# Software-pipelining the expert pairs on the tensor engine: gather moved between halves of the down projection, b_down staged in the activation buffer, two more slot pairs of single weight loads

A Trainium2 kernel in raw Bass, reviewed for correctness before it was run.

## The reference

~~~python
import jax, jax.numpy as jnp
from jax import lax
import numpy as np
D_MODEL = 1024
BATCH = 1
SEQ = 256
DEPTH = 1
CHUNK = 64
N_MEM = 256
EPS = 1e-6
ROPE_THETA = 10000.0
RET_HEADS = 4
RET_DK = 64
RET_DV = 128
SWA_HEADS = 4
SWA_KV_HEADS = 2
SWA_DH = 64
SWA_WINDOW = 128
SWA_WIN_CHUNKS = SWA_WINDOW // CHUNK
MEM_HEADS = 4
MEM_DH = 64
N_EXPERTS = 32
TOP_K = 4
D_EXPERT = D_MODEL
SWIGLU_LIMIT = 7.0
SWIGLU_ALPHA = 1.702
MOE_BLOCK = 256
RET_QK_W = RET_HEADS * RET_DK
RET_V_W = RET_HEADS * RET_DV
SWA_Q_W = SWA_HEADS * SWA_DH
SWA_KV_W = SWA_KV_HEADS * SWA_DH
MEM_Q_W = MEM_HEADS * MEM_DH
MEM_KV_W = 2 * MEM_HEADS * MEM_DH
MIX_WIDTH = RET_V_W + SWA_Q_W + MEM_Q_W
IN_SPLITS = (RET_QK_W, RET_QK_W, RET_V_W, RET_V_W, SWA_Q_W, SWA_KV_W, SWA_KV_W, MEM_Q_W)
IN_WIDTH = RET_QK_W * 2 + RET_V_W * 2 + SWA_Q_W + SWA_KV_W * 2 + MEM_Q_W
kernel_name = "hybrid_retention_swa_memory_moe_block"
def rms_norm(x, g):
    xf = x.astype(jnp.float32)
    y = xf * lax.rsqrt(jnp.mean(xf * xf, axis=-1, keepdims=True) + EPS)
    return (y * g.astype(jnp.float32)).astype(x.dtype)
def rope_tables(positions, dim):
    inv = ROPE_THETA ** (-jnp.arange(0, dim, 2, dtype=jnp.float32) / dim)
    ang = positions.astype(jnp.float32)[..., None] * inv
    return jnp.cos(ang), jnp.sin(ang)
def apply_rope(x, cos, sin):
    x1, x2 = jnp.split(x.astype(jnp.float32), 2, axis=-1)
    c = cos[:, :, None, :]
    s = sin[:, :, None, :]
    return jnp.concatenate([x1 * c - x2 * s, x2 * c + x1 * s], axis=-1).astype(x.dtype)
def retention(q, k, v, g, positions):
    B, S = q.shape[0], q.shape[1]
    nc = S // CHUNK
    f32 = jnp.float32
    cos, sin = rope_tables(positions, RET_DK)
    q = apply_rope(q, cos, sin).astype(f32)
    k = apply_rope(k, cos, sin).astype(f32) * (RET_DK ** -0.5)
    log_gamma = jnp.log1p(-(2.0 ** (-5.0 - jnp.arange(RET_HEADS, dtype=f32))))
    idx = jnp.arange(CHUNK, dtype=f32)
    intra = jnp.exp(log_gamma[:, None, None] * jnp.abs(idx[:, None] - idx[None, :]))
    q_dec = jnp.exp(log_gamma[:, None] * (idx + 1.0)[None, :]).T
    k_dec = jnp.exp(log_gamma[:, None] * (CHUNK - 1.0 - idx)[None, :]).T
    chunk_dec = jnp.exp(log_gamma * CHUNK)
    qc = q.reshape(B, nc, CHUNK, RET_HEADS, RET_DK)
    kc = k.reshape(B, nc, CHUNK, RET_HEADS, RET_DK)
    vc = v.astype(f32).reshape(B, nc, CHUNK, RET_HEADS, RET_DV)
    scores = jnp.einsum('bnihd,bnjhd->bnhij', qc, kc) * intra
    o_intra = jnp.einsum('bnhij,bnjhe->bnihe', scores, vc)
    kv = jnp.einsum('bnjhd,bnjhe->bnhde', kc * k_dec[None, None, :, :, None], vc)
    def step(state, kv_n):
        return state * chunk_dec[None, :, None, None] + kv_n, state
    _, prev = lax.scan(step, jnp.zeros((B, RET_HEADS, RET_DK, RET_DV), f32), jnp.moveaxis(kv, 1, 0))
    prev = jnp.moveaxis(prev, 0, 1)
    o_inter = jnp.einsum('bnihd,bnhde->bnihe', qc * q_dec[None, None, :, :, None], prev)
    o = (o_intra + o_inter).reshape(B, S, RET_HEADS, RET_DV)
    o = o * lax.rsqrt(jnp.mean(o * o, axis=-1, keepdims=True) + EPS)
    o = jax.nn.silu(g.astype(f32)) * o
    return o.reshape(B, S, RET_V_W).astype(v.dtype)
def sliding_window_attention(q, k, v, q_gain, k_gain, sinks, positions):
    B, S = q.shape[0], q.shape[1]
    nc = S // CHUNK
    grp = SWA_HEADS // SWA_KV_HEADS
    f32 = jnp.float32
    cos, sin = rope_tables(positions, SWA_DH)
    q = apply_rope(rms_norm(q, q_gain), cos, sin)
    k = apply_rope(rms_norm(k, k_gain), cos, sin)
    qc = q.astype(f32).reshape(B, nc, CHUNK, SWA_KV_HEADS, grp, SWA_DH)
    kc = k.astype(f32).reshape(B, nc, CHUNK, SWA_KV_HEADS, SWA_DH)
    vc = v.astype(f32).reshape(B, nc, CHUNK, SWA_KV_HEADS, SWA_DH)
    pad = SWA_WIN_CHUNKS - 1
    pw = ((0, 0), (pad, 0), (0, 0), (0, 0), (0, 0))
    kp = jnp.pad(kc, pw)
    vp = jnp.pad(vc, pw)
    kb = jnp.concatenate([kp[:, w:w + nc] for w in range(SWA_WIN_CHUNKS)], axis=2)
    vb = jnp.concatenate([vp[:, w:w + nc] for w in range(SWA_WIN_CHUNKS)], axis=2)
    logits = jnp.einsum('bnihgd,bnjhd->bnhgij', qc, kb) * (SWA_DH ** -0.5)
    key_chunk = (jnp.arange(nc)[:, None] - pad
                 + (jnp.arange(SWA_WIN_CHUNKS * CHUNK) // CHUNK)[None, :])
    valid = key_chunk >= 0
    logits = jnp.where(valid[None, :, None, None, None, :], logits, -jnp.inf)
    sink = sinks.astype(f32).reshape(SWA_KV_HEADS, grp)[None, None, :, :, None, None]
    m = jnp.maximum(jnp.max(logits, axis=-1, keepdims=True), sink)
    p = jnp.exp(logits - m)
    attn = p / (jnp.sum(p, axis=-1, keepdims=True) + jnp.exp(sink - m))
    o = jnp.einsum('bnhgij,bnjhd->bnihgd', attn, vb)
    return o.reshape(B, S, SWA_Q_W).astype(v.dtype)
def memory_attention(q, mk, mv, q_gain, k_gain):
    B, S = q.shape[0], q.shape[1]
    f32 = jnp.float32
    qn = rms_norm(q, q_gain).astype(f32)
    kn = rms_norm(mk, k_gain).astype(f32)
    logits = jnp.einsum('bshd,bmhd->bhsm', qn, kn) * (MEM_DH ** -0.5)
    attn = jax.nn.softmax(logits, axis=-1)
    o = jnp.einsum('bhsm,bmhd->bshd', attn, mv.astype(f32))
    return o.reshape(B, S, MEM_Q_W).astype(mv.dtype)
def moe_ffn(h, w_router, b_router, w_up, b_up, w_down, b_down):
    B, S, D = h.shape
    T = B * S
    TK = T * TOP_K
    ht = h.reshape(T, D)
    logits = (ht @ w_router + b_router).astype(jnp.float32)
    top_val, top_idx = lax.top_k(logits, TOP_K)
    gates = jax.nn.softmax(top_val, axis=-1)
    flat_e = top_idx.reshape(TK).astype(jnp.int32)
    flat_t = jnp.arange(TK, dtype=jnp.int32) // TOP_K
    flat_g = gates.reshape(TK)
    order = jnp.argsort(flat_e)
    se = flat_e[order]
    counts = jnp.zeros((N_EXPERTS,), jnp.int32).at[flat_e].add(1)
    starts = jnp.cumsum(counts) - counts
    padded = ((counts + MOE_BLOCK - 1) // MOE_BLOCK) * MOE_BLOCK
    pad_ends = jnp.cumsum(padded)
    pad_starts = pad_ends - padded
    dest = pad_starts[se] + (jnp.arange(TK, dtype=jnp.int32) - starts[se])
    n_rows = ((TK + MOE_BLOCK - 1) // MOE_BLOCK) * MOE_BLOCK + N_EXPERTS * MOE_BLOCK
    n_blocks = n_rows // MOE_BLOCK
    row_tok = jnp.full((n_rows,), T, jnp.int32).at[dest].set(flat_t[order])
    row_gate = jnp.zeros((n_rows,), jnp.float32).at[dest].set(flat_g[order])
    block_e = jnp.minimum(
        jnp.searchsorted(pad_ends, jnp.arange(n_blocks, dtype=jnp.int32) * MOE_BLOCK, side='right'),
        N_EXPERTS - 1).astype(jnp.int32)
    h_pad = jnp.concatenate([ht, jnp.zeros((1, D), ht.dtype)], axis=0)
    def expert_block(args):
        e, tok, gate = args
        xb = h_pad[tok]
        hu = xb @ w_up[e] + b_up[e]
        x_glu, x_lin = jnp.split(hu, 2, axis=-1)
        x_glu = jnp.minimum(x_glu, SWIGLU_LIMIT)
        x_lin = jnp.clip(x_lin, -SWIGLU_LIMIT, SWIGLU_LIMIT)
        act = x_glu * jax.nn.sigmoid(SWIGLU_ALPHA * x_glu) * (x_lin + 1.0)
        y = act @ w_down[e] + b_down[e]
        return y * gate[:, None].astype(y.dtype)
    y = lax.map(expert_block, (block_e, row_tok.reshape(n_blocks, MOE_BLOCK),
                               row_gate.reshape(n_blocks, MOE_BLOCK)))
    out = jax.ops.segment_sum(y.reshape(n_rows, D), row_tok, num_segments=T + 1)[:T]
    return out.reshape(B, S, D).astype(h.dtype)
def setup_inputs(seed: int = 0) -> dict:
    key = jax.random.key(seed)
    ks = jax.random.split(key, 24)
    f32 = jnp.float32
    nrm = lambda k, shape, s: jax.random.normal(k, shape, f32) * s
    gain = lambda k, shape: 1.0 + 0.02 * jax.random.normal(k, shape, f32)
    x = jax.random.normal(ks[0], (BATCH, SEQ, D_MODEL), f32)
    mem = jax.random.normal(ks[1], (BATCH, N_MEM, D_MODEL), f32)
    offsets = jax.random.randint(ks[2], (BATCH, 1), 0, 64, dtype=jnp.int32) * CHUNK
    positions = (offsets + jnp.arange(SEQ, dtype=jnp.int32)[None, :]).astype(jnp.int32)
    return {
        "x": x,
        "mem": mem,
        "positions": positions,
        "g_mix": gain(ks[3], (DEPTH, D_MODEL)),
        "g_mem": gain(ks[4], (DEPTH, D_MODEL)),
        "w_in": nrm(ks[5], (DEPTH, D_MODEL, IN_WIDTH), D_MODEL ** -0.5),
        "w_mem_kv": nrm(ks[6], (DEPTH, D_MODEL, MEM_KV_W), D_MODEL ** -0.5),
        "swa_q_gain": gain(ks[7], (DEPTH, SWA_DH)),
        "swa_k_gain": gain(ks[8], (DEPTH, SWA_DH)),
        "swa_sinks": nrm(ks[9], (DEPTH, SWA_HEADS), 0.5),
        "mem_q_gain": gain(ks[10], (DEPTH, MEM_DH)),
        "mem_k_gain": gain(ks[11], (DEPTH, MEM_DH)),
        "w_out": nrm(ks[12], (DEPTH, MIX_WIDTH, D_MODEL), MIX_WIDTH ** -0.5),
        "g_ffn": gain(ks[13], (DEPTH, D_MODEL)),
        "w_router": nrm(ks[14], (DEPTH, D_MODEL, N_EXPERTS), D_MODEL ** -0.5),
        "b_router": nrm(ks[15], (DEPTH, N_EXPERTS), 0.01),
        "w_up": nrm(ks[16], (DEPTH, N_EXPERTS, D_MODEL, 2 * D_EXPERT), D_MODEL ** -0.5),
        "b_up": nrm(ks[17], (DEPTH, N_EXPERTS, 2 * D_EXPERT), 0.01),
        "w_down": nrm(ks[18], (DEPTH, N_EXPERTS, D_EXPERT, D_MODEL), D_EXPERT ** -0.5),
        "b_down": nrm(ks[19], (DEPTH, N_EXPERTS, D_MODEL), 0.01),
    }
def reference(x, mem, positions, g_mix, g_mem, w_in, w_mem_kv, swa_q_gain, swa_k_gain, swa_sinks,
              mem_q_gain, mem_k_gain, w_out, g_ffn, w_router, b_router, w_up, b_up, w_down, b_down):
    B, S = x.shape[0], x.shape[1]
    split_at = []
    acc = 0
    for w in IN_SPLITS[:-1]:
        acc += w
        split_at.append(acc)
    for l in range(DEPTH):
        h = rms_norm(x, g_mix[l])
        proj = h @ w_in[l]
        rq, rk, rv, rg, sq, sk, sv, mq = jnp.split(proj, split_at, axis=-1)
        mkv = rms_norm(mem, g_mem[l]) @ w_mem_kv[l]
        mk, mv = jnp.split(mkv, 2, axis=-1)
        n_mem = mem.shape[1]
        o_ret = retention(rq.reshape(B, S, RET_HEADS, RET_DK), rk.reshape(B, S, RET_HEADS, RET_DK),
                          rv.reshape(B, S, RET_HEADS, RET_DV), rg.reshape(B, S, RET_HEADS, RET_DV),
                          positions)
        o_swa = sliding_window_attention(sq.reshape(B, S, SWA_HEADS, SWA_DH),
                                         sk.reshape(B, S, SWA_KV_HEADS, SWA_DH),
                                         sv.reshape(B, S, SWA_KV_HEADS, SWA_DH),
                                         swa_q_gain[l], swa_k_gain[l], swa_sinks[l], positions)
        o_mem = memory_attention(mq.reshape(B, S, MEM_HEADS, MEM_DH),
                                 mk.reshape(B, n_mem, MEM_HEADS, MEM_DH),
                                 mv.reshape(B, n_mem, MEM_HEADS, MEM_DH),
                                 mem_q_gain[l], mem_k_gain[l])
        x = x + jnp.concatenate([o_ret, o_swa, o_mem], axis=-1) @ w_out[l]
        x = x + moe_ffn(rms_norm(x, g_ffn[l]), w_router[l], b_router[l], w_up[l], b_up[l],
                        w_down[l], b_down[l])
    return x
_drawn_inputs = setup_inputs
def setup_inputs(seed=0):
    import zlib
    import numpy as np
    out = dict(_drawn_inputs(seed))
    spreads = {}
    factors = {'g_mem': 7.977,
     'swa_q_gain': 19.191,
     'swa_k_gain': 27.685,
     'swa_sinks': 8.0,
     'mem_q_gain': 6.196,
     'mem_k_gain': 5.577,
     'b_up': 36.727,
     'b_down': 42.49,
     'g_ffn': 4.505,
     'b_router': 7.242}
    for name, (base, spread) in spreads.items():
        noise = np.random.default_rng([zlib.crc32(name.encode()), seed]).standard_normal(out[name].shape)
        drawn = base * np.exp(spread * noise) if base else spread * noise
        out[name] = __import__('jax').numpy.asarray(drawn.astype(out[name].dtype))
    for name, factor in factors.items():
        out[name] = (out[name] * factor).astype(out[name].dtype)
    return out
~~~

## The kernel before

This version passed the check below.

Parts that the change does not touch are left out, as marked.

~~~python
from contextlib import ExitStack
import numpy as np
import concourse.bass as bass
from concourse import mybir
P = 128
CHUNK = 64
EPS = 1e-6
ROPE_THETA = 10000.0
RET_HEADS, RET_DV = 4, 128
SWA_HEADS, SWA_KV_HEADS = 4, 2
MEM_HEADS = 4
DH = 64
TOP_K = 4
LIMIT = 7.0
ALPHA = 1.702
SCALE = DH ** -0.5
MASKED = -1e30
FAR = 1e9
GONE = 3.0e38
SLOTS = 64
RING = 12
SLOT_COLS = 4096
# ... lines 23 to 25 left out
ALU = mybir.AluOpType
ACT = mybir.ActivationFunctionType
AX_X = mybir.AxisListType.X
TWO_PI_HI = 6.28125
TWO_PI_MID = float(np.float32(np.round((2 * np.pi - TWO_PI_HI) * 2.0 ** 20) / 2.0 ** 20))
TWO_PI_LO = float(np.float32(2 * np.pi - TWO_PI_HI - TWO_PI_MID))
ROUND = 12582912.0
PI = float(np.float32(np.pi)) - 2.0 ** -22
CONST_WIDTHS = {"ident": P, "iota": SLOTS, "half": 2, "row": 18, "before": P, "inv": DH // 2, "band": 6, "dist": 3 * P}
CONST_AT = {}
CONST_COLS = 0
# ... lines 37 to 39 left out
KEPT_CONSTS, EARLY_CONSTS = CONST_AT["row"][1], CONST_AT["before"][1]
ROW_WIDTHS = {"swa_q": DH, "swa_k": DH, "mem_q": DH, "mem_k": DH, "sinks": SWA_HEADS, "b_router": 32}
ROW_AT = {}
ROW_COLS = 0
# ... lines 44 to 71 left out
def layer_kernel(nc, x, mem, x_turned, mem_turned, positions, w_mq, w_in, w_mem_kv, small_params, w_out_rows, w_router, w_moe, b_up,
                 b_down, constants, out):
    _, S, D = x.shape
    E = w_router.shape[2]
    F = b_up.shape[2] // 2
    TILES = S // P
    KD = D // P
    KF = F // P
    PAIRS = E // 2
    BLOCKS = S // SLOTS
    N = 512
    MQ_BANKS = RV_BANKS = RET_O_BANKS = (2, 7)
    MIXED_BANKS = (0, 1, 3, 4)
    HEAD_BANKS = (5, 6, 0, 1)
    RET_BANKS = (2, 7, 3, 4)
    H2_BANKS, H2_LAST = (2, 7, 5, 6), 3
    ROUTE_BANKS = (2, 5)
    FIRST_GATHER_BANKS, GATHER_BANKS = (6, 7), (1, 3)
    DOWN_BANKS, TURN_BANKS, BACK_BANK = (0, 2), (0, 1), 2
    RESULT_BANKS = (4, 5, 6, 7)
    assert (S, D, F, E) == (256, 1024, 1024, P // 4) and mem.shape[1] == S
    MIX_CHUNKS = 8
    UP_CHUNKS = KD
    DOWN_CHUNKS = KF // 2
    PAIR_CHUNKS = UP_CHUNKS + DOWN_CHUNKS
    TWOS = PAIR_CHUNKS // 2
    assert RING == PAIR_CHUNKS
    FIRST_ORDER = (0, 1, 4, 5, 2, 3, 6, 7, 8, 9, 10, 11)
    SECOND_PIECES = {0: (0, 1, 2, 4), 1: (0, 2, 4), 4: (0, 2, 4), 5: (0, 2, 4)}
    SINGLES, LATE_SLOT = 10, 10
    TWO_LOADS = [int(sum(1 + (j == LATE_SLOT) + (len(SECOND_PIECES[j]) - 1 if j in SECOND_PIECES else 1 if j < SINGLES else 0.5)
                         for j in (2 * d, 2 * d + 1))) for d in range(TWOS)]
    FIRST_PIECES = (0, 1, 2, 4, 6, KD)
    GAIN_COLS = 3 * KD
    FILLING = 8
    with ExitStack() as ctx:
        def sb(name, shape, dt=F32):
            return ctx.enter_context(nc.sbuf_tensor(name, shape, dt))
        def sem(name):
            return ctx.enter_context(nc.semaphore(name))
        psum = ctx.enter_context(nc.psum_tensor("psum", [P, 8, N], F32))
# ... lines 113 to 227 left out
        swa_w_in = [sem(f"swa_w_in{i}") for i in range(len(FIRST_PIECES) - 1)]
        bup_in, bdown_in, out_written = sem("bup_in"), sem("bdown_in"), sem("out_written")
        w_mq_in, w_mem_in = sem("w_mq_in"), sem("w_mem_in")
        w_group_in, w_out_in = [sem(f"w_group_in{n}") for n in range(3)], [sem(f"w_out_in{n}") for n in range(2)]
# ... lines 232 to 235 left out
        half_used = sem("half_used")
        slot_used = sem("slot_used")
        dve_step, pool_step = sem("dve_step"), sem("pool_step")
        squares = {n: sem(f"squares_{n}") for n in ("mem", "x", "mk", "mq", "swa", "ret", "ffn")}
# ... lines 240 to 270 left out
        sel_ready, gated_ready, whose_ready = sem("sel_ready"), sem("gated_ready"), sem("whose_ready")
        biased, gathered, xt_ready = sem("biased"), sem("gathered"), sem("xt_ready")
        glu_ready, lin1_ready = sem("glu_ready"), sem("lin1_ready")
        sig_ready, act_ready = sem("sig_ready"), sem("act_ready")
        up_done = sem("up_done")
        up_read = sem("up_read")
        gatesT_ready, bdown_used = sem("gatesT_ready"), sem("bdown_used")
        gated_turned, back_ready = sem("gated_turned"), sem("back_ready")
        act_turned, actT_ready = sem("act_turned"), sem("actT_ready")
        y_half = sem("y_half")
        down_half, y_ready, combined, y_added = sem("down_half"), sem("y_ready"), sem("combined"), sem("y_added")
        def pair_used(q):
            return q * PAIR_CHUNKS + (MIX_CHUNKS + PAIR_CHUNKS)
        block = ctx.enter_context(nc.Block())
        def overflowing(eng):
            eng.wait_ge(count_ready, 1)
            return eng.value_load(count_i[0:1, 0:1], min_val=0, max_val=S) > SLOTS
        def further_blocks(eng, pair):
            with eng.Fori(0, BLOCKS - 1) as b:
                with eng.Fori(0, PAIRS) as p:
                    pair(b * PAIRS + p, p)
        def x_piece(i):
            return slice((KD - FIRST_PIECES[i + 1]) * S, (KD - FIRST_PIECES[i]) * S + (0 if i else GAIN_COLS))
        @block.sync
        def _(sp):
# ... lines 296 to 319 left out
            def first_chunk(j):
                sp.dma_start(slots[j], chunk(j)).then_inc(two_in[j // 2], 16)
            sp.wait_ge(slot_used, 3)
            for n in range(2):
                sp.dma_start(w_out[n], w_out_rows[n]).then_inc(w_out_in[n], 16)
            sp.wait_ge(squares["mem"], TILES)
            first_chunk(0)
            for j in range(1, 4):
                sp.wait_ge(slot_used, 3 + j)
                first_chunk(j)
            sp.wait_ge(memP_turned, MEM_HEADS)
# ... lines 331 to 338 left out
            first_chunk(8)
            sp.wait_ge(slot_used, MIX_CHUNKS - 1)
            first_chunk(9)
            for i, part in enumerate((slice(SLOT_COLS // 2, SLOT_COLS), slice(0, SLOT_COLS // 2))):
# ... lines 343 to 349 left out
            def wait_used(q, j):
                sp.wait_ge(slot_used, q * PAIR_CHUNKS + (MIX_CHUNKS - PAIR_CHUNKS + j + 1))
            def credit(d):
                for arrived in (odd_in[d],) if d < TWOS - 1 else (tenth_half_in, *quarters_in):
                    sp.sem_inc(arrived, 16)
            def second_pair():
# ... lines 356 to 369 left out
                for d in range(TWOS):
                    credit(d)
            def pair(q, p, single=0):
                for d in range(TWOS):
                    if d < single:
                        for i, done in enumerate((two_in[d], odd_in[d])):
                            wait_used(q, 2 * d + i)
# ... lines 377 to 381 left out
            def pair_before_last():
                q = PAIRS - 2
                for d in range(TWOS - 1):
                    wait_used(q, 2 * d + 1)
# ... lines 386 to 392 left out
            def last_pair():
                q = PAIRS - 1
                for j in range(PAIR_CHUNKS):
                    wait_used(q, j)
                    src = chunk(q * PAIR_CHUNKS + j)
                    if j == PAIR_CHUNKS - 2:
                        arrived = two_in[j // 2], tenth_half_in
                    elif j == PAIR_CHUNKS - 1:
                        arrived = quarters_in
                    else:
                        arrived = (odd_in if j % 2 else two_in)[j // 2],
                    size = SLOT_COLS // len(arrived)
                    for k, done in enumerate(arrived):
                        part = slice(k * size, (k + 1) * size)
                        sp.dma_start(slots[j][:, part], src[:, part]).then_inc(done, 16)
            def store_result():
                for n in range(2):
                    for t in range(TILES):
                        sp.wait_ge(y_added, 2 * n + t + 1)
                        sp.dma_start(out[0, t * P:(t + 1) * P, n * N:(n + 1) * N], xy[:, t, n * N:(n + 1) * N]
                                     ).then_inc(out_written, 16)
            second_pair()
            pair(2, 2, single=3)
            pair(3, 3, single=1)
            with sp.Fori(4, PAIRS - 2) as q:
                pair(q, q)
            pair_before_last()
            last_pair()
            with sp.If(overflowing(sp)):
                further_blocks(sp, lambda r, p: pair(r + PAIRS, p))
                store_result()
            with sp.Else():
                store_result()
            sp.wait_ge(out_written, 16 * 4)
        @block.gpsimd
        def _(pool):
            count = [0]
            def step(ins):
                count[0] += 1
# ... lines 432 to 457 left out
        def _(act):
# ... lines 459 to 563 left out
                spare = XT_cols[:, t * N:(t + 1) * N]
                nc.scalar.activation(spare, xy[:, t, n * N:(n + 1) * N], ACT.Square, accum_out=ss_half[:, c:c + 1]
                                     ).then_inc(squares["ffn"], 1)
            square_half(0)
            square_half(1)
            for t in range(TILES):
                square_half(2 + t)
                act.wait_ge(top_ready, t + 1)
                nc.scalar.activation(powers[:, t], logits[:, t], ACT.Exp, bias=top_neg[:, t:t + 1])
                nc.scalar.activation(top_g[:, t], top_v[:, t, 0:TOP_K], ACT.Exp, bias=top_neg[:, t:t + 1],
                                     accum_out=top_sum[:, t:t + 1]).then_inc(top_exp, 1)
            act.wait_ge(gates_turned, 1)
            nc.scalar.activation(gatesT[0:E], psum[0:E, 4, 0:256].rearrange("p (t n) -> p t n", t=TILES), ACT.Copy
                                 ).then_inc(gatesT_ready, 1)
            def pair(q, bdown=False):
                for i in range(2):
                    act.wait_ge(glu_ready, 2 * q + (i + 1))
                    nc.scalar.activation(sig, glu, ACT.Sigmoid, scale=ALPHA).then_inc(sig_ready, 1)
                    if i == 0:
                        act.wait_ge(gated_turned, q + 1)
                        nc.scalar.activation(back, psum[:, BACK_BANK, 0:256].rearrange("p (t n) -> p t n", t=TILES), ACT.Copy
                                             ).then_inc(back_ready, 1)
                    elif bdown:
                        act.wait_ge(act_ready, 2 * q + 2)
                        act.dma_start(Y[0:E, :], b_down[0]).then_inc(bdown_in, 16)
                    act.wait_ge(act_turned, 2 * q + (i + 1))
                    nc.scalar.activation(actT[:, 4 * i:4 * i + 4],
                                         psum[:, TURN_BANKS[i]].rearrange("p (k s) -> p k s", k=4), ACT.Copy
                                         ).then_inc(actT_ready, 1)
                for n in range(2):
                    if n == 0:
                        act.wait_ge(down_half, q + 1)
                        if bdown:
                            act.wait_ge(bdown_used, 1)
                    else:
                        act.wait_ge(slot_used, pair_used(q))
                    parts = ((0, N // 2, y_half), (N // 2, N, y_ready)) if n == 1 else ((0, N, y_ready),)
                    for lo, hi, ready in parts:
                        nc.scalar.activation(Y[:, n * N + lo:n * N + hi], psum[:, DOWN_BANKS[n], lo:hi], ACT.Copy
                                             ).then_inc(ready, 1)
            pair(0)
            pair(1, bdown=True)
            with act.Fori(2, PAIRS) as q:
                pair(q)
            with act.If(overflowing(act)):
                further_blocks(act, lambda r, p: pair(r + PAIRS))
        @block.vector
        def _(dve):
            V = nc.vector
# ... lines 613 to 831 left out
            def take_gathered(q, i, banks=GATHER_BANKS):
                dve.wait_ge(gathered, 2 * q + (i + 1))
                turned_gain(XT[:, 4 * i:4 * i + 4], psum[:, banks[i]], 2 * KD, 4 * i, 4, P).then_inc(xt_ready, 1)
            for b in range(BLOCKS):
                last = V.tensor_scalar(place[:, :, b * E:(b + 1) * E], spots, -1.0 - b * SLOTS, None, ALU.add)
# ... lines 837 to 839 left out
            turned_gain(XT[:, 0:2], psum[:, 6, 0:2 * P], 2 * KD, 0, 2, P).then_inc(xt_first, 1)
            turned_gain(XT[:, 2:4], psum[:, 6, 2 * P:4 * P], 2 * KD, 2, 2, P).then_inc(xt_ready, 1)
            dve.wait_ge(counted, 1)
            step(V.tensor_reduce(count_f, psum[:, 4, 256:256 + E], AX_X, ALU.max))
            V.tensor_copy(count_i, count_f[0:1]).then_inc(count_ready, 1)
            take_gathered(0, 1, FIRST_GATHER_BANKS)
            def pair(q, p, first=False):
                if not first:
                    for i in range(2):
                        take_gathered(q, i)
                build_sel(q + 1)
                if not first:
                    dve.wait_ge(back_ready, q)
                build_gated(q, p)
                for i in range(2):
                    dve.wait_ge(up_done, 4 * q + (2 * i + 1))
                    V.tensor_scalar(glu, psum[:, i], LIMIT, None, ALU.min).then_inc(glu_ready, 1)
                    dve.wait_ge(up_done, 4 * q + (2 * i + 2))
                    V.tensor_scalar(lin, psum[:, 2 + i], LIMIT, -LIMIT, ALU.min, ALU.max).then_inc(up_read, 1)
                    dve.wait_ge(up_read, 2 * q + (i + 1))
                    V.scalar_tensor_tensor(out=lin, in0=lin, scalar=1.0, in1=glu, op0=ALU.add, op1=ALU.mult
                                           ).then_inc(lin1_ready, 1)
                    dve.wait_ge(lin1_ready, 2 * q + (i + 1))
                    dve.wait_ge(sig_ready, 2 * q + (i + 1))
                    V.tensor_tensor(sig, lin, sig, ALU.mult).then_inc(act_ready, 1)
                    if i == 0:
                        dve.wait_ge(act_ready, 2 * q + 1)
                        dve.wait_ge(biased, q + 1)
                        build_whose(p + 1)
            def add_result(done):
                for c in range(4):
                    n, t = c // 2, c % 2
                    dve.wait_ge(combined, done - 3 + c)
                    part = xy[:, t, n * N:(n + 1) * N]
                    V.tensor_tensor(part, psum[:, RESULT_BANKS[c]], part, ALU.add).then_inc(y_added, 1)
            pair(0, 0, first=True)
            with dve.Fori(1, PAIRS) as q:
# ... lines 877 to 883 left out
        def _(pe):
# ... lines 885 to 913 left out
            def project(n, t, b, done, steps=range(KD), used=0):
                pe.wait_ge(w_group_in[n], 16)
                for k in steps:
                    mm = pe.matmul(psum[:, b], hT[:, k, t * P:(t + 1) * P], w_group_sb[n][:, k],
                                   start=k == 0, stop=k == KD - 1)
                    if used and k == steps[0]:
                        mm.then_inc(slot_used, used)
                if k == KD - 1:
                    mm.then_inc(done, 1)
# ... lines 923 to 934 left out
            pe.wait_ge(mv_ready, 2)
            turn_heads(lambda t, g: mk[:, t, g * P:(g + 1) * P], 5, 2, turnedA)
            turn_heads(lambda t, g: mq[:, t, g * P:(g + 1) * P], 6, 2, turnedA)
            pe.wait_ge(swa_qk_ready, 2)
            pe.wait_ge(sv_ready, 2)
            turn_heads(lambda t, g: sqk[:, t, g * P:(g + 1) * P], 0, 2, turnedA)
            turn_heads(lambda t, g: sqk[:, t, 256:384], 1, 1, turnedA)
            pe.wait_ge(mq_ready, 2)
            project(1, 1, RV_BANKS[1], rv_done, range(4))
            pe.wait_ge(turnsA_ready, 4)
            for g in range(MEM_HEADS // 2):
                for t in range(TILES):
                    for h in (2 * g, 2 * g + 1):
                        r = DH * (h % 2)
                        mm = pe.matmul(psum[:, HEAD_BANKS[h], t * 256:(t + 1) * 256], mqT[r:r + DH, g, t * P:(t + 1) * P],
                                       mkT[r:r + DH, g, :], start=True, stop=True)
                        if t == TILES - 1:
                            mm.then_inc(mem_scored, 1)
# ... lines 953 to 956 left out
            pe.wait_ge(rv_ready, 2)
            turn_heads(lambda t, g: rqk[:, t, g * P:(g + 1) * P], 2, 2, turnedB)
            turn_heads(lambda t, g: rqk[:, t, (2 + g) * P:(3 + g) * P], 7, 2, turnedB)
            pe.wait_ge(mem_exp, 2 * MEM_HEADS)
            for g in range(2):
                for t in range(TILES):
                    for h in (g, g + 2):
                        r = DH * (h // 2)
                        mm = pe.matmul(psum[:, HEAD_BANKS[h], t * P:(2 * t + 1) * P],
                                       sqT[r:r + DH, g, t * P:(t + 1) * P], skT[r:r + DH, 0:(t + 1) * P],
                                       start=True, stop=True)
                        if t == TILES - 1:
                            mm.then_inc(swa_scored, 1)
            project(2, 1, 4, rg_done)
            def score_ret(g):
                for b in range(2):
                    for h in (2 * g, 2 * g + 1):
                        r = DH * (h % 2)
                        if h == 3 and b == 0:
                            pe.wait_ge(rg_ready, 2)
                        mm = pe.matmul(psum[:, RET_BANKS[h], b * 256:256 + b * P], rkT[r:r + DH, g, b * P:(b + 1) * P],
                                       rqT[r:r + DH, g, b * P:2 * P], start=True, stop=True)
                        if b == 1:
                            mm.then_inc(ret_scored, 1)
                        elif h == 0:
                            mm.then_inc(slot_used, 1)
            pe.wait_ge(turnsB_ready, 2)
            pe.wait_ge(rg_ready, 1)
# ... lines 985 to 994 left out
            for g in range(2):
                pe.wait_ge(retP_ready, 2 * g + 2)
                for h in (2 * g, 2 * g + 1):
                    mm = pe.matmul(psum[:, RET_O_BANKS[0], h * P:(h + 1) * P], retP[:, h, 0:P], rv[:, 0, h * P:(h + 1) * P],
                                   start=True, stop=True)
                if g == 1:
                    mm.then_inc(ret_read, 1)
                for h in (2 * g, 2 * g + 1):
                    pe.matmul(psum[:, RET_O_BANKS[1], h * P:(h + 1) * P], retP[:, h, P:2 * P], rv[:, 0, h * P:(h + 1) * P],
                              start=True, stop=False)
                    mm = pe.matmul(psum[:, RET_O_BANKS[1], h * P:(h + 1) * P], retP[:, h, 2 * P:3 * P],
                                   rv[:, 1, h * P:(h + 1) * P], start=False, stop=True)
            mm.then_inc(ret_read, 1)
            for g in range(2):
# ... lines 1009 to 1021 left out
            for g in range(2):
                pe.wait_ge(swaPT_ready, 2 * g + 2)
                for c, (t, b) in enumerate(((0, 0), (1, 0), (1, 1))):
                    for r in range(2):
                        h = 2 * g + r
                        first = g * 256 + t * P
                        mm = pe.matmul(psum[r * DH:(r + 1) * DH, 4, first:first + P], sv[:, b, g * DH:(g + 1) * DH],
                                       swaPT[:, h, c * P:(c + 1) * P], start=b == 0, stop=b == t)
            mm.then_inc(swa_read, 1)
            def mix(c, steps):
                n, t = c // 2, c % 2
                for i in steps:
                    k = (6, 7, 4, 5, 0, 1, 2, 3)[i]
                    if i == 4 and n == 0:
                        pe.wait_ge(cat_ret, t + 1)
                    mm = pe.matmul(psum[:, MIXED_BANKS[c]], catT[:, k, t * P:(t + 1) * P],
                                   w_out_sb[n][:, k], start=i == 0, stop=i == KD - 1)
                    if c == 3 and i == KD // 2 - 1:
                        mm.then_inc(half_used, 1)
                if i == KD - 1:
                    mm.then_inc(mixed, 1)
            def turn_h2(c):
# ... lines 1044 to 1048 left out
                for k in range(4):
                    first = (4 * i + k) * P
                    bank, col = (H2_LAST, k - 2) if c == 3 and k >= 2 else (H2_BANKS[c], k)
                    if c == 3 and k == 2:
                        pe.wait_ge(x2_ready, c + 1)
                    mm = turn(psum[:, bank, col * P:(col + 1) * P], xy[:, t, first:first + P])
                    if k == 0 and c in (1, 3):
                        mm.then_inc(slot_used, 1)
                    elif c == 3 and k == 1:
                        mm.then_inc(h2_half, 1)
                mm.then_inc(h2_turned, 1)
            def route(t, steps=range(KD)):
                for k in steps:
                    if t == 1 and k == 4:
                        pe.wait_ge(h2T_half, 1)
                    elif k % 4 == 0 or (t == 1 and k == 6):
                        pe.wait_ge(h2T_ready, 2 * (k // 4) + t + 1)
                    mm = pe.matmul(psum[:, ROUTE_BANKS[t], 0:E], hT[:, k, t * P:(t + 1) * P], wr[:, k],
# ... lines 1067 to 1069 left out
            def count(t):
                pe.wait_ge(chosen_ready, t + 1)
                here = psum[:, ROUTE_BANKS[t], 64:64 + E]
                mm = pe.matmul(here, before, chosen[:, t], start=True, stop=t == 0)
                if t == 1:
                    mm = pe.matmul(here, ones, chosen[:, 0], start=False, stop=True)
                mm.then_inc(placed, 1)
            pe.wait_ge(swaPT_ready, 4)
# ... lines 1078 to 1098 left out
            route(0)
            mix(3, range(5, 7))
            count(0)
            mix(3, range(7, 8))
            route(1, range(2))
            turn_h2(3)
            route(1, range(2, KD))
            def bias(p, banks, start=False):
                for n in banks:
                    rows = slice(n * E, (n + 1) * E)
                    mm = pe.matmul(psum[:, n], whose[rows, :], bup_rows[rows, :], start=start, stop=False,
                                   skip_group_check=True)
                return mm
            def gather(q, ks=range(KD), banks=GATHER_BANKS):
                pe.wait_ge(sel_ready, q + 1)
                for k in ks:
                    c = (k % 4) * P
                    for t in range(TILES):
                        mm = pe.matmul(psum[:, banks[k // 4], c:c + P], xy[:, t, k * P:(k + 1) * P], sel[:, t],
                                       start=t == 0, stop=t == TILES - 1)
                    if k % 4 == 3:
                        mm.then_inc(gathered, 1)
            def gather_first(t, ks):
                pe.wait_ge((sel_first, sel_ready)[t], 1)
                for k in ks:
                    c = (k % 4) * P
                    mm = pe.matmul(psum[:, FIRST_GATHER_BANKS[k // 4], c:c + P], xy[:, t, k * P:(k + 1) * P], sel[:, t],
                                   start=t == 0 and k == ks[0], stop=t == 1, skip_group_check=True)
                if t == 1:
                    mm.then_inc(gathered, 1)
            gather_first(0, range(KD // 2))
            count(1)
            pe.wait_ge(bup_in, 16 * 4)
            pe.wait_ge(whose_ready, 1)
            bias(0, (0, 2), start=True)
            gather_first(1, range(KD // 2))
            pe.matmul(psum[:, 4, 256:256 + E], ones, chosen[:, 0], start=True, stop=False)
            pe.matmul(psum[:, 4, 256:256 + E], ones, chosen[:, 1], start=False, stop=True).then_inc(counted, 1)
            def turn_gates():
                pe.wait_ge(count_ready, 1)
                pe.wait_ge(gates_ready, TILES)
                for t in range(TILES):
                    mm = turn(psum[0:E, 4, t * P:(t + 1) * P], gates[:, t])
                mm.then_inc(gates_turned, 1)
            def combine(q, cs=range(4), start=False):
                pe.wait_ge(back_ready, q + 1)
                for c in cs:
                    n, t = c // 2, c % 2
                    pe.wait_ge(y_ready, 2 * q + (n + 1))
                    pe.matmul(psum[:, RESULT_BANKS[c]], back[:, t], Y[:, n * N:(n + 1) * N], start=start, stop=False,
                              skip_group_check=True).then_inc(combined, 1)
            def combine_bdown(cs):
                pe.wait_ge(gatesT_ready, 1)
                pe.wait_ge(bdown_in, 16)
                for c in cs:
                    n, t = c // 2, c % 2
                    mm = pe.matmul(psum[:, RESULT_BANKS[c]], gatesT[0:E, t], Y[0:E, n * N:(n + 1) * N], start=False, stop=False,
                                   skip_group_check=True)
                if c == 3:
                    mm.then_inc(bdown_used, 1)
            def turn_act(q, i):
                pe.wait_ge(act_ready, 2 * q + (i + 1))
                for k in range(4):
                    mm = turn(psum[:, TURN_BANKS[i], k * P:(k + 1) * P], sig[:, k * P:(k + 1) * P])
                mm.then_inc(act_turned, 1)
            def wait_chunk(q, j, first):
                if first:
                    if j % 2 == 0:
                        pe.wait_ge(two_in[j // 2], 48 if j == LATE_SLOT else 32)
                elif j % 2 == 0:
                    pe.wait_ge(two_in[j // 2], q * 16 + 16 * (TWO_LOADS[j // 2] - 1))
                elif j < PAIR_CHUNKS - 1:
                    pe.wait_ge(odd_in[j // 2], q * 16)
            def pair(q, p, first=False, second=False, own=False):
                half = UP_CHUNKS // 2
                order = FIRST_ORDER[:UP_CHUNKS] if first else range(UP_CHUNKS)
                for place, j in enumerate(order):
                    if first and j == 0:
                        pe.wait_ge(xt_first, 1)
                    elif not first and j == 0:
                        pe.wait_ge(up_read, 2 * q)
                        gather(q, range(KD // 2))
                        pe.wait_ge(y_ready, 2 * q)
                        pe.wait_ge(xt_ready, 2 * q + 1)
                    elif first and j == 1:
                        pe.wait_ge(xt_ready, 1)
                    elif j == 1:
                        gather(q, range(KD // 2, KD))
                        if not own:
                            combine(q - 1, (2,), start=second)
                    elif j == 2:
                        if not first and not own:
                            combine(q - 1, (3,), start=second)
                        pe.wait_ge(xt_ready, 2 * q + 2)
                    if j == half - 1 and not first:
                        pe.wait_ge(whose_ready, q + 1)
                        bias(p, (0, 2))
                    elif j == (UP_CHUNKS - 1 if first else half + 1):
                        bias(p, (1, 3)).then_inc(biased, 1)
                    if j == (UP_CHUNKS - 1 if first else half + 2):
                        pe.wait_ge(gated_ready, q + 1)
                        pe.wait_ge(up_read, 2 * q + 1)
                        turn(psum[:, BACK_BANK, 0:P], gated[:, 0])
                        turn(psum[:, BACK_BANK, P:2 * P], gated[:, 1]).then_inc(gated_turned, 1)
                    if j == UP_CHUNKS - 1:
                        turn_act(q, 0)
                    wait_chunk(q, j, first)
                    weights = [slots[j][:, k * 2 * F:(k + 1) * 2 * F] for k in range(2)]
                    last = j % half == half - 1
                    for i in range(2):
                        k = 2 * (j % half) + i
                        for part in range(2):
                            bank = j // half + 2 * part
                            for e in range(2):
                                r = e * SLOTS
                                column = (2 * part + e) * N
                                mm = pe.matmul(psum[r:r + SLOTS, bank], XT[:, k, r:r + SLOTS],
                                               weights[i][:, column:column + N],
                                               start=k == 0 and not (first and j < half),
                                               stop=k == KD - 1, skip_group_check=True)
                                if place > 0 and order[place - 1] == half - 1 and i + part + e == 0:
                                    mm.then_inc(slot_used, 1)
                            if first and j == 0 and i + part == 0:
                                mm.then_inc(half_used, 1)
                            if last and i == 1:
                                mm.then_inc(up_done, 1)
                        if first and i == 0 and j in SECOND_PIECES:
                            mm.then_inc(half_used, 1)
                        if first and i == 0 and j == half + 1:
                            gather_first(0, range(KD // 2, KD))
                            gather_first(1, range(KD // 2, KD))
                        elif first and i == 0 and j == 2:
                            turn_gates()
                    if not last:
                        mm.then_inc(slot_used, 1)
                pe.wait_ge(back_ready, q + 1)
                for i in range(DOWN_CHUNKS):
                    if i == 1:
                        turn_act(q, 1)
                    if i % 2 == 0:
                        pe.wait_ge(actT_ready, 2 * q + (i // 2 + 1))
                    last = i == DOWN_CHUNKS - 1
                    slot = slots[UP_CHUNKS + i]
                    wait_chunk(q, UP_CHUNKS + i, first)
                    for n in range(2):
                        if not first and i == DOWN_CHUNKS - 2 and n == 1:
                            pe.wait_ge(tenth_half_in, q * 16)
                        for k in range(2):
                            if last and (n, k) == (1, 1):
                                combine(q, (0, 1), start=first)
                            if last and not first:
                                pe.wait_ge(quarters_in[2 * n + k], q * 16)
                            for e in range(2):
                                r = e * SLOTS
                                column = ((2 * n + k) * 2 + e) * N
                                mm = pe.matmul(psum[r:r + SLOTS, DOWN_BANKS[n]], actT[:, 2 * i + k, r:r + SLOTS],
                                               slot[:, column:column + N],
                                               start=i == 0 and k == 0, stop=last and k == 1)
                                if i + k + n + e == 0:
                                    mm.then_inc(slot_used, 1)
                            if last and k == 1 and n == 0:
                                mm.then_inc(down_half, 1)
                    mm.then_inc(slot_used, 1)
                    if second and i == DOWN_CHUNKS - 2:
                        combine_bdown(range(4))
                if own:
                    combine(q, (2, 3))
            pair(0, 0, first=True)
            pair(1, 1, second=True)
            overflow = overflowing(pe)
            with pe.Fori(2, PAIRS) as q:
                pair(q, q)
            pe.wait_ge(y_half, PAIRS)
            pe.matmul(psum[:, RESULT_BANKS[2], 0:N // 2], back[:, 0], Y[:, N:N + N // 2], start=False, stop=False,
                      skip_group_check=True)
            pe.wait_ge(y_ready, 2 * PAIRS)
            pe.matmul(psum[:, RESULT_BANKS[2], N // 2:N], back[:, 0], Y[:, N + N // 2:2 * N], start=False, stop=False,
                      skip_group_check=True).then_inc(combined, 1)
            combine(PAIRS - 1, (3,))
            with pe.If(overflow):
                further_blocks(pe, lambda r, p: pair(r + PAIRS, p, own=True))
def by_rows(w):
    k, n = w.shape[0] // P, w.shape[1]
    return w.reshape(k, P, n).transpose(1, 0, 2).reshape(P, k * n)
def up_chunks(w):
    e, d, n = w.shape
    w = w.reshape(e // 2, 2, d // (2 * P), 2, P, 2, 2, n // 4).transpose(0, 6, 2, 4, 3, 5, 1, 7)
    return w.reshape(e // 2, d // P, P, 2 * n)
def down_chunks(w):
    e, f, n = w.shape
    w = w.reshape(e // 2, 2, f // (2 * P), 2, P, 2, n // 2).transpose(0, 2, 4, 5, 3, 1, 6)
    return w.reshape(e // 2, f // (2 * P), P, 4 * n)
def in_order(up, down):
    chunks = np.concatenate([up, down], 1)
    a, j, r, c = chunks.shape
    return chunks.reshape(a * j // 2, 2, r, c).transpose(0, 2, 1, 3).reshape(a * j // 2, r, 2 * c)
def turned_rows(x):
    n, d = x.shape
    return x.reshape(n, d // P, P).transpose(2, 1, 0)
def kernel(**inputs):
    import concourse.bacc as bacc
    from concourse.bass_utils import run_bass_kernel_spmd
    nc = bacc.Bacc("TRN2", target_bir_lowering=False, num_devices=1, dynamic_dma_scratch_size=1024)
    a = {name: np.asarray(value) for name, value in inputs.items()}
    gains = [a[name].reshape(-1, P) for name in ("g_mix", "g_mem", "g_ffn")]
    w_in = a["w_in"][0]
    params = [a[name] for name in ("swa_q_gain", "swa_k_gain", "mem_q_gain", "mem_k_gain", "swa_sinks", "b_router")]
    arrays = {
# ... lines 1307 to 1312 left out
        "w_router": a["w_router"], "w_moe": in_order(up_chunks(a["w_up"][0]), down_chunks(a["w_down"][0])), "b_up": a["b_up"],
        "b_down": a["b_down"],
        "constants": shape_constants(a["w_router"].shape[2]),
    }
    arrays = {name: np.ascontiguousarray(value) for name, value in arrays.items()}
    args = [nc.dram_tensor(f"in_{name}", a.shape, mybir.dt.from_np(a.dtype), kind="ExternalInput").ap()
            for name, a in arrays.items()]
    out = nc.dram_tensor("out_0", arrays["x"].shape, F32, kind="ExternalOutput").ap()
# ... lines 1321 to 1324 left out
~~~

## The change

The change splits each expert pair's tensor-engine work into `up` and `down`, and places the gather for the next pair between down chunks 0–1 and 2–3. The next pair's `XT` is then ready earlier, and the tensor engine has work while the second half of `actT` is copied out. The `b_down` rows now land in `actT_cols` before pair 1 fills it, and are combined during `up(1)` rather than borrowing `Y` late. Pair 3 of the weight stream uses single-chunk loads for its first three slot pairs.

~~~diff
--- before.py
+++ after.py
@@ -412,9 +412,9 @@
                         sp.dma_start(out[0, t * P:(t + 1) * P, n * N:(n + 1) * N], xy[:, t, n * N:(n + 1) * N]
                                      ).then_inc(out_written, 16)
             second_pair()
             pair(2, 2, single=3)
-            pair(3, 3, single=1)
+            pair(3, 3, single=3)
             with sp.Fori(4, PAIRS - 2) as q:
                 pair(q, q)
             pair_before_last()
             last_pair()
@@ -575,27 +575,27 @@
             act.wait_ge(gates_turned, 1)
             nc.scalar.activation(gatesT[0:E], psum[0:E, 4, 0:256].rearrange("p (t n) -> p t n", t=TILES), ACT.Copy
                                  ).then_inc(gatesT_ready, 1)
             def pair(q, bdown=False):
+                if bdown:
+                    act.wait_ge(slot_used, pair_used(q - 1))
+                    act.dma_start(actT_cols[0:E, :], b_down[0]).then_inc(bdown_in, 16)
                 for i in range(2):
                     act.wait_ge(glu_ready, 2 * q + (i + 1))
                     nc.scalar.activation(sig, glu, ACT.Sigmoid, scale=ALPHA).then_inc(sig_ready, 1)
                     if i == 0:
                         act.wait_ge(gated_turned, q + 1)
                         nc.scalar.activation(back, psum[:, BACK_BANK, 0:256].rearrange("p (t n) -> p t n", t=TILES), ACT.Copy
                                              ).then_inc(back_ready, 1)
-                    elif bdown:
-                        act.wait_ge(act_ready, 2 * q + 2)
-                        act.dma_start(Y[0:E, :], b_down[0]).then_inc(bdown_in, 16)
+                    if bdown and i == 0:
+                        act.wait_ge(bdown_used, 1)
                     act.wait_ge(act_turned, 2 * q + (i + 1))
                     nc.scalar.activation(actT[:, 4 * i:4 * i + 4],
                                          psum[:, TURN_BANKS[i]].rearrange("p (k s) -> p k s", k=4), ACT.Copy
                                          ).then_inc(actT_ready, 1)
                 for n in range(2):
                     if n == 0:
                         act.wait_ge(down_half, q + 1)
-                        if bdown:
-                            act.wait_ge(bdown_used, 1)
                     else:
                         act.wait_ge(slot_used, pair_used(q))
                     parts = ((0, N // 2, y_half), (N // 2, N, y_ready)) if n == 1 else ((0, N, y_ready),)
                     for lo, hi, ready in parts:
@@ -1110,8 +1110,9 @@
                                    skip_group_check=True)
                 return mm
             def gather(q, ks=range(KD), banks=GATHER_BANKS):
                 pe.wait_ge(sel_ready, q + 1)
+                pe.wait_ge(up_read, 2 * q)
                 for k in ks:
                     c = (k % 4) * P
                     for t in range(TILES):
                         mm = pe.matmul(psum[:, banks[k // 4], c:c + P], xy[:, t, k * P:(k + 1) * P], sel[:, t],
@@ -1146,17 +1147,16 @@
                     n, t = c // 2, c % 2
                     pe.wait_ge(y_ready, 2 * q + (n + 1))
                     pe.matmul(psum[:, RESULT_BANKS[c]], back[:, t], Y[:, n * N:(n + 1) * N], start=start, stop=False,
                               skip_group_check=True).then_inc(combined, 1)
-            def combine_bdown(cs):
+            def combine_bdown():
                 pe.wait_ge(gatesT_ready, 1)
                 pe.wait_ge(bdown_in, 16)
-                for c in cs:
+                for c in range(4):
                     n, t = c // 2, c % 2
-                    mm = pe.matmul(psum[:, RESULT_BANKS[c]], gatesT[0:E, t], Y[0:E, n * N:(n + 1) * N], start=False, stop=False,
+                    mm = pe.matmul(psum[:, RESULT_BANKS[c]], gatesT[0:E, t], actT_cols[0:E, n * N:(n + 1) * N], start=False, stop=False,
                                    skip_group_check=True)
-                if c == 3:
-                    mm.then_inc(bdown_used, 1)
+                mm.then_inc(bdown_used, 1)
             def turn_act(q, i):
                 pe.wait_ge(act_ready, 2 * q + (i + 1))
                 for k in range(4):
                     mm = turn(psum[:, TURN_BANKS[i], k * P:(k + 1) * P], sig[:, k * P:(k + 1) * P])
@@ -1168,25 +1168,21 @@
                 elif j % 2 == 0:
                     pe.wait_ge(two_in[j // 2], q * 16 + 16 * (TWO_LOADS[j // 2] - 1))
                 elif j < PAIR_CHUNKS - 1:
                     pe.wait_ge(odd_in[j // 2], q * 16)
-            def pair(q, p, first=False, second=False, own=False):
+            def up(q, p, first=False, second=False, own=False):
                 half = UP_CHUNKS // 2
                 order = FIRST_ORDER[:UP_CHUNKS] if first else range(UP_CHUNKS)
                 for place, j in enumerate(order):
                     if first and j == 0:
                         pe.wait_ge(xt_first, 1)
-                    elif not first and j == 0:
-                        pe.wait_ge(up_read, 2 * q)
-                        gather(q, range(KD // 2))
+                    elif first and j == 1:
+                        pe.wait_ge(xt_ready, 1)
+                    elif j == 0:
                         pe.wait_ge(y_ready, 2 * q)
                         pe.wait_ge(xt_ready, 2 * q + 1)
-                    elif first and j == 1:
-                        pe.wait_ge(xt_ready, 1)
-                    elif j == 1:
-                        gather(q, range(KD // 2, KD))
-                        if not own:
-                            combine(q - 1, (2,), start=second)
+                    elif j == 1 and not own:
+                        combine(q - 1, (2,), start=second)
                     elif j == 2:
                         if not first and not own:
                             combine(q - 1, (3,), start=second)
                         pe.wait_ge(xt_ready, 2 * q + 2)
@@ -1199,8 +1195,10 @@
                         pe.wait_ge(gated_ready, q + 1)
                         pe.wait_ge(up_read, 2 * q + 1)
                         turn(psum[:, BACK_BANK, 0:P], gated[:, 0])
                         turn(psum[:, BACK_BANK, P:2 * P], gated[:, 1]).then_inc(gated_turned, 1)
+                    if j == half + 2 and second:
+                        combine_bdown()
                     if j == UP_CHUNKS - 1:
                         turn_act(q, 0)
                     wait_chunk(q, j, first)
                     weights = [slots[j][:, k * 2 * F:(k + 1) * 2 * F] for k in range(2)]
@@ -1230,10 +1228,10 @@
                         elif first and i == 0 and j == 2:
                             turn_gates()
                     if not last:
                         mm.then_inc(slot_used, 1)
-                pe.wait_ge(back_ready, q + 1)
-                for i in range(DOWN_CHUNKS):
+            def down(q, chunks, first=False):
+                for i in chunks:
                     if i == 1:
                         turn_act(q, 1)
                     if i % 2 == 0:
                         pe.wait_ge(actT_ready, 2 * q + (i // 2 + 1))
@@ -1258,26 +1256,36 @@
                                     mm.then_inc(slot_used, 1)
                             if last and k == 1 and n == 0:
                                 mm.then_inc(down_half, 1)
                     mm.then_inc(slot_used, 1)
-                    if second and i == DOWN_CHUNKS - 2:
-                        combine_bdown(range(4))
-                if own:
-                    combine(q, (2, 3))
-            pair(0, 0, first=True)
-            pair(1, 1, second=True)
+            def own_pair(q, p):
+                gather(q)
+                up(q, p, own=True)
+                down(q, range(DOWN_CHUNKS))
+                combine(q, (2, 3))
+            first_chunks, last_chunks = range(2), range(2, DOWN_CHUNKS)
+            up(0, 0, first=True)
+            down(0, first_chunks, first=True)
+            gather(1)
+            down(0, last_chunks, first=True)
+            up(1, 1, second=True)
+            down(1, first_chunks)
             overflow = overflowing(pe)
             with pe.Fori(2, PAIRS) as q:
-                pair(q, q)
+                gather(q)
+                down(q - 1, last_chunks)
+                up(q, q)
+                down(q, first_chunks)
+            down(PAIRS - 1, last_chunks)
             pe.wait_ge(y_half, PAIRS)
             pe.matmul(psum[:, RESULT_BANKS[2], 0:N // 2], back[:, 0], Y[:, N:N + N // 2], start=False, stop=False,
                       skip_group_check=True)
             pe.wait_ge(y_ready, 2 * PAIRS)
             pe.matmul(psum[:, RESULT_BANKS[2], N // 2:N], back[:, 0], Y[:, N + N // 2:2 * N], start=False, stop=False,
                       skip_group_check=True).then_inc(combined, 1)
             combine(PAIRS - 1, (3,))
             with pe.If(overflow):
-                further_blocks(pe, lambda r, p: pair(r + PAIRS, p, own=True))
+                further_blocks(pe, lambda r, p: own_pair(r + PAIRS, p))
 def by_rows(w):
     k, n = w.shape[0] // P, w.shape[1]
     return w.reshape(k, P, n).transpose(1, 0, 2).reshape(P, k * n)
 def up_chunks(w):
~~~

## The check

The check is the build for the chip, then a run in the instruction-level simulator with its race detector on. The run must end, and the outputs must be finite and agree with the reference within bounds. The ways it can end:

A. it passes
B. a data race: two accesses to the same memory (SBUF, PSUM or DRAM) that nothing orders, a PSUM bank conflict among them
C. a semaphore race: a wait that different increments can meet, or an increment or clear that is not ordered with a wait and can change what the wait sees
D. deadlock or hang: instructions wait on each other for ever, whether the build finds the cycle, the simulator stops, or the run times out
E. NaN or inf turns up in an output or on the way
F. wrong values: finite, but they differ from the reference by more than the check allows
G. a read of memory that was never written or still holds another tile's data, or an access out of bounds
H. the build refuses the kernel: no space, an operand or instruction that the hardware rules do not allow, or a check of the builder such as low-precision accumulation
I. the chip stops the program with an error

## The review, before the run

**PSUM bank 1: gather against the turned activations (least trusted).** The constants are unchanged: `TURN_BANKS = (0, 1)` and `GATHER_BANKS = (1, 3)`. `turn_act(q, 1)` runs at `i == 1` in `down` and fills all 512 columns of bank 1 with four 128-column transposes. ScalarE then waits `act_turned` for 2q+2, reads `psum[:, TURN_BANKS[1]]` into `actT[:, 4:8]`, and increments `actT_ready`.

The old PE order waited for that copy before touching bank 1 again. Chunk i = 2 waited `actT_ready` for 2q+2, and `gather(q+1)` came only after the whole `down`.

The new order is `down(0, first_chunks)`, `gather(1)`, `down(0, last_chunks)`. `first_chunks` is `range(2)`, so it includes `turn_act(0, 1)` but not the i = 2 wait. For k = 0..3, `gather(1)` writes bank 1, columns 0..511.

The waits between the two bank-1 writers are:
- `wait_chunk(0, 9)` depends on a weight DMA only.
- `sel_ready >= 2` comes from `build_sel(1)`, which DVE issues before it waits for any `up_done` of pair 0.
- `up_read >= 2` shows that DVE has read banks 1 and 3 as up results, which precedes the transposes.

None of these follows ScalarE's read of bank 1. PE's gather write and ACT's copy are therefore unordered on the same bytes. Chunk 9's eight 512-column matmuls probably give ACT time to finish, but that is timing and not ordering. The loop repeats it: `gather(q)` follows `down(q-1, first_chunks)` for q = 2..15. On the chip, the Trainium skill's PSUM page calls any two engines on one bank and quadrant at once a collision that raises an error. The missing line is a wait for `actT_ready >= 2*q` before the bank-1 half of `gather(q)`.

**Bank 3.** Its last reader before the gather is DVE's `lin`, which `up_read` covers. Safe.

**Bank 2 without `wait_ge(back_ready, q + 1)`.** The `back` copy precedes the first `actT` copy on ACT, and `down` waits `actT_ready` for 2q+1. In-order completion covers it, as it does for the `powers`/`top_exp` pair.

**Banks 0 and 2 across the gather.** The down groups stay open while gather starts groups in banks 1 and 3. The zero regions differ, so no partial sum is lost. `up(q)` still waits `y_ready` for 2q.

**b_down in `actT_cols`.** ACT waits `slot_used` for `pair_used(0)` = 20, so every pair-0 read of `actT` is finished. PE waits `bdown_in >= 16`. ACT waits `bdown_used` before rewriting `actT`. All four result banks were started by `combine(0, …)`: c = 0, 1 in `down(0)`, and c = 2, 3 at j = 1 and 2 of `up(1)`. `combine_bdown` at j = 6 follows them.

**Deadlock.** To reach j = 6 of `up(1)`, PE needs pair 1's first-half `up_read` and `gated_ready`. In its pair 1, ACT needs only `slot_used` at 20, `glu_ready` and `gated_turned` before its `bdown_used` wait. No cycle.

**Counts.** `slot_used` gains 3 in down chunks 0–1 (for j = 7, 8, 9) and 2 in chunks 2–3, still 12 per pair. `gathered` is 2 after the first gathers and 4 after `gather(1)`, matching 2q+2 at q = 1. `down(q-1, last_chunks)` forms its waits from q−1.

**Reuse of SBUF.** `XT` is rewritten only after `gathered`, which follows the previous `up`. `sel` is rebuilt after both `gathered` counts. `back` is read by `combine` before ACT's next gated waits, and `Y` before the `up_done` that DVE's next `glu` waits for.

**Sync stream.** `single=3` for pair 3 repeats pair 2's pattern. `odd_in[1]` and `odd_in[2]` reach 48 by DMA instead of by credit, and each load waits for its slot's release.

**Shapes and build.** `actT_cols` is not defined in the visible text. The parallel name `XT_cols` suggests it exists as the flat [128, 1024] view. Numerics do not change: each result bank still adds `b_down` after pair 0 and before pair 1.

Chances: A 8%, B 82%, C 2%, D 2%, E 0%, F 2%, G 1%, H 2%, I 1%.

Forecast: B.

## The result

The version failed with a data race.

~~~text
PsumBankConflict: PSUM bank conflict (core 0): Activation READ(psum) and the earlier PE WRITE(psum) both use PSUM bank 1, partitions 0-31, and nothing orders them: the earlier instruction is PE instruction #401 and engine Activation is only synchronized with PE instructions through #391. Two engines may not access one 2048-byte PSUM bank within the same 32-partition quadrant at the same time, reads included and whether or not their bytes overlap (here partitions 0-127 on PE and 0-127 on Activation): the bank is one single-ported RAM per partition and the hardware does not arbitrate. On trn2 the NEFF runs to completion and NRT reports TRAINIUM_NC_ERROR_TYPE_PSUM_COLLISION (NRT_EXEC_COMPLETED_WITH_ERR, code 1004), a colliding read can return corrupted data and a colliding Activation or DVE write is mostly dropped; measured for every pairing of a PE write, an Activation read or write and a DVE read or write in one block, clean across quadrants and across banks. Order the two with a semaphore wait, or put them on different banks. (neuron-cc's scheduler fences such pairs, in a pass concourse does not run; Tile serializes the accesses to each PSUM bank.)
Prior Instruction I-1964 :  PE Matmult out=[dt.float32@psum_set+512:[[4096, 128], [1, 128]]] in=[dt.float32@everything_set+52786:[[57048, 128], [1, 128]], dt.float32@everything_set+50200:[[57048, 128], [1, 128]]] start_tensor_calc=False stop_tensor_calc=True tile_size=(128, 128) tile_position=(0, 0) 
Current Instruction I-656 : ACT Activation wait:S[act_turned]>=2 out=[dt.float32@everything_set+54962:[[57048, 128], [1, 512]]] in=[dt.float32@psum_set+512:[[4096, 128], [1, 512]], 0, 1, 0] func=ActivationFunctionType.Copy  update:S[actT_ready]++1
~~~

## The repair

A later version passed the same check. Against the failing version:

~~~diff
--- before.py
+++ after.py
@@ -1106,18 +1106,19 @@
             def bias(p, banks, start=False):
                 for n in banks:
                     rows = slice(n * E, (n + 1) * E)
                     mm = pe.matmul(psum[:, n], whose[rows, :], bup_rows[rows, :], start=start, stop=False,
                                    skip_group_check=True)
                 return mm
             def gather(q, ks=range(KD), banks=GATHER_BANKS):
                 pe.wait_ge(sel_ready, q + 1)
                 pe.wait_ge(up_read, 2 * q)
+                pe.wait_ge(actT_ready, 2 * q)
                 for k in ks:
                     c = (k % 4) * P
                     for t in range(TILES):
                         mm = pe.matmul(psum[:, banks[k // 4], c:c + P], xy[:, t, k * P:(k + 1) * P], sel[:, t],
                                        start=t == 0, stop=t == TILES - 1)
                     if k % 4 == 3:
                         mm.then_inc(gathered, 1)
             def gather_first(t, ks):
                 pe.wait_ge((sel_first, sel_ready)[t], 1)
~~~

## Why

PSUM bank 1 has three uses in the expert loop. Chunks 4 to 7 of `up` accumulate into it (`bank = j // half + 2 * part` with part 0), and DVE reads that result into `glu`. `TURN_BANKS = (0, 1)` makes it the target of `turn_act(q, 1)`. `GATHER_BANKS` is `(1, 3)`, so it is also the target of `gather` for k = 0..3.

The change puts the gather behind the transposes with no wait on the transposes' reader between them. The lines are:
- `down(0, first_chunks, first=True)` followed by `gather(1)`, with `first_chunks` equal to `range(2)`.
- In the loop, `gather(q)` at the top of a trip, following `down(q, first_chunks)` of the trip before (on the first trip, `down(1, first_chunks)` ahead of the loop).

Order of events for pair 0:
1. At i = 1, `turn_act(0, 1)` writes four transposes into bank 1. The last one increments `act_turned` to 2.
2. ScalarE's copy waits for `act_turned` to reach 2, reads all 512 columns of bank 1 into `actT[:, 4:8]`, and increments `actT_ready` to 2.
3. PE does not wait for that copy. Chunk 1 has no `actT_ready` wait, because the wait is under `if i % 2 == 0`.
4. PE issues the eight matmuls of chunk 1 (two n, two k, two e) and enters `gather(1)`. That waits for `sel_ready` at 2 and `up_read` at 2, neither of which depends on the copy.

The message fits this order. The Activation carries `wait:S[act_turned]>=2` and updates `actT_ready`. The PE write goes to `psum_set+512`, which is column 0 of bank 1, with start False and stop True: the t = 1 matmul of k = 0. If #391 is the last transpose, the eight chunk matmuls are #392 to #399, and the two gather matmuls of k = 0 are #400 and #401. The message names #391 and #401.

In the old order the i = 2 wait for `actT_ready` at 2q + 2 stood before every later write to bank 1. Moving the gather ahead of that wait removed the edge.

The repair adds one line to `gather`: `pe.wait_ge(actT_ready, 2 * q)`. For q = 1 the value is 2, exactly the count that the copy in step 2 produces. For q in the loop it is the count after the second copy of pair q − 1.

It stands before the first matmul, and the increment sits on the reading Activation, so the read is complete before PE overwrites the bank. This is a real ordering, not a silenced check. The i = 2 wait in `down(q - 1, last_chunks)` asks for the same value, so in the normal stream the wait has only moved earlier.

The line adds no cycle. The copy needs `act_turned`, which PE has already raised in code order. For pair 1, the earlier `bdown_used` wait is met by `combine_bdown()` inside `up(1)`.

The `actT_cols` staging, the move of `combine_bdown`, `single=3` and the removed `back_ready` wait have nothing to do with the fault. The repair leaves them alone and passes.

The evidence does not settle what the copy would have read in the failing version. Nor does it show whether the checked inputs take the overflow branch with `own_pair`.

## On a chip

It can fail there too, depending on timing. The tool's message and the Trainium skill's PSUM page both say that a TensorE write and a ScalarE read of one bank and quadrant at the same time raise a collision error (code 1004) and that the read can return wrong data. Here that could put bad values into `actT`, whenever the two really overlap; a gather write that finished before the copy began would corrupt `actT` without any collision.

## The review in hindsight

The review was right, and the deciding step was listing the waits between the two writers of bank 1 and finding that "None of these follows ScalarE's read of bank 1." It also noticed that `first_chunks` stops before the i = 2 wait, and it named the wait that the repair adds.

There is a small flaw. It said "`wait_chunk(0, 9)` depends on a weight DMA only", but with `first` set and an odd j, `wait_chunk` issues no wait at all: the only one is under `if j % 2 == 0`. It also guessed that "Chunk 9's eight 512-column matmuls probably give ACT time to finish". The message instead lists the gather's write as the earlier instruction and the copy as the current one, so the run's order does not show that margin; it does not settle the timing on a chip either. The review rightly did not lean on it.

Its clearances of the other changed parts agree with the passing repaired version, as far as that run exercises them.

## What to carry to other kernels

When a loop body is cut in two and other work is moved into the gap, list every wait that used to stand before the moved work. A wait in the second half may have been the only thing releasing a PSUM bank that the moved work writes.
For each bank with two or more uses, find every reader of the earlier use and ask which wait on the next writer's engine follows that read. A wait that a different reader satisfies, as `up_read` does here for a still earlier use of the bank, does not by itself cover it.
